# A change to a kernel

A Trainium2 kernel in raw Bass. Each change is traced through the code before it is run; then its result is given, and at the end why.

## The inputs

From the reference program:

~~~python
D_MODEL = 1024
BATCH = 1
SEQ = 256
DEPTH = 2
N_EVEN = (DEPTH + 1) // 2
N_ODD = DEPTH // 2
D_HYENA = D_MODEL // 2
HYENA_ORDER = 2
SHORT_CONV = 3
FILTER_EMB = 33
FILTER_ORDER = 64
DECAY_FAST_PCT = 0.3
DECAY_SLOW_PCT = 1.5
DECAY_TARGET = 1e-2
HEAD_DIM = 64
N_Q_HEADS = (D_MODEL - D_HYENA) // HEAD_DIM
N_KV_HEADS = 2
WINDOW = 128
BLOCK = 128
D_IN0 = (HYENA_ORDER + 1) * D_HYENA + (N_Q_HEADS + 2 * N_KV_HEADS) * HEAD_DIM
RWKV_HEAD = 64
RWKV_HEADS = D_MODEL // RWKV_HEAD
LORA_W = 64
LORA_A = 64
LORA_G = 160
GN_EPS = 64e-5
D_FF = 2816
NORM_EPS = 1e-6
kernel_name = 'hybrid_hyena_swa_rwkv7_macaron_encoder'
~~~

The reference program's inputs, by name, type and shape:

~~~text
x: float32 [1, 256, 1024]
ffn1_norm: float32 [2, 1024]
ffn1_wg: float32 [2, 1024, 2816]
ffn1_wu: float32 [2, 1024, 2816]
ffn1_wd: float32 [2, 2816, 1024]
mix_norm: float32 [2, 1024]
ffn2_norm: float32 [2, 1024]
ffn2_wg: float32 [2, 1024, 2816]
ffn2_wu: float32 [2, 1024, 2816]
ffn2_wd: float32 [2, 2816, 1024]
ab_w_in: float32 [1, 1024, 2304]
ab_conv_w: float32 [1, 3, 1536]
ab_conv_b: float32 [1, 1536]
hy_f1_w: float32 [1, 33, 64]
hy_f1_b: float32 [1, 64]
hy_f2_w: float32 [1, 64, 64]
hy_f2_b: float32 [1, 64]
hy_f3_w: float32 [1, 64, 64]
hy_f3_b: float32 [1, 64]
hy_f4_w: float32 [1, 64, 1024]
hy_sin_freq: float32 [1, 64]
hy_bias: float32 [1, 512]
attn_q_norm: float32 [1, 64]
attn_k_norm: float32 [1, 64]
attn_sink: float32 [1, 8]
ab_w_out: float32 [1, 1024, 1024]
rw_mu: float32 [1, 6, 1024]
rw_w_r: float32 [1, 1024, 1024]
rw_w_k: float32 [1, 1024, 1024]
rw_w_v: float32 [1, 1024, 1024]
rw_w_o: float32 [1, 1024, 1024]
rw_w0: float32 [1, 2, 1024]
rw_w1: float32 [1, 2, 1024, 64]
rw_w2: float32 [1, 2, 64, 1024]
rw_a0: float32 [1, 2, 1024]
rw_a1: float32 [1, 2, 1024, 64]
rw_a2: float32 [1, 2, 64, 1024]
rw_g1: float32 [1, 1024, 160]
rw_g2: float32 [1, 160, 1024]
rw_k_k: float32 [1, 1024]
rw_k_a: float32 [1, 1024]
rw_r_k: float32 [1, 16, 64]
rw_ln_w: float32 [1, 1024]
rw_ln_b: float32 [1, 1024]
~~~

## The kernel

This version passes the check below. Parts that the changes do not touch are left out, as marked.

~~~python
import math
from contextlib import ExitStack
import numpy as np
import concourse.bass as bass
from concourse import mybir
P = 128
C = 1024
L = 256
CT = C // P
F = 2816
FT = F // P
HT = 4
NQ, NKV, HD = 8, 2, 64
LORA_G = 160
CH = 64
NCH = L // CH
NU = 2 * NCH
BLK = CT * P
# ... lines 19 to 21 left out
IN_STEPS, OUT_STEPS, RKV_STEPS, O_STEPS = 6, 3, 10, 4
# ... lines 23 to 30 left out
S_RKV = S_FFN[2] + FFN_STEPS
S_O = S_RKV + RKV_STEPS
S_FFN[3] = S_O + O_STEPS
STEPS = S_FFN[3] + FFN_STEPS
OUT_AT = [(0, 0), (0, 1), (0, 2), (1, 0), (1, 1), (2, 0), (2, 1), (2, 2)]
O_AT = [(0, 2), (1, 0), (1, 1), (1, 2), (2, 0), (2, 1), (3, 0), (3, 1)]
def blocks_in(s):
# ... lines 38 to 40 left out
    return {S_OUT + 1: 2, S_O + 2: 2, S_O + 3: 2}.get(s, 3)
# ... lines 42 to 50 left out
LEVELS = [2, 4, 8, 16, 32]
ARENA = 18390
_cn = [("ones", P), ("ident", P), ("istack", CH), ("blockones", P), ("sel", CT * 16), ("selt", CT * P), ("perm", P),
       ("first", 2 * CH), ("first_incl", 4 * CH), ("strict_incl", 2 * P), ("level", len(LEVELS) * 2 * CH), ("reset", L)]
# ... lines 55 to 69 left out
def build(nc, io):
# ... lines 71 to 77 left out
    with ctx:
# ... lines 79 to 87 left out
        raw = sb("raw", [P, 2, 3 * BLK])
        w_offset = nc.sbuf_base
        WH = sb("WH", [P, 2, 3 * BLK], f32r)
        WL = sb("WL", [P, 2, 3 * BLK], f32r)
# ... lines 92 to 101 left out
        scan = nc.alloc_sbuf_tensor_at("scan", [P, 4 * 3 * BLK], fp32, offset=w_offset)
        scan3 = nc.alloc_sbuf_tensor_at("scan3", [P, 4 * L], fp32, offset=p_offset)
        scan2 = nc.alloc_sbuf_tensor_at("scan2", [P, 2 * CT * L], fp32, offset=h_offset)
        gu_bank = ctx.enter_context(nc.psum_tensor("gu_bank", [P, 2, 2, 512], fp32))
        bank = [gu_bank[:, i // 2, i % 2, :] for i in range(4)]
# ... lines 107 to 138 left out
        def parts(s):
            n = blocks_in(s) if isinstance(s, int) else 3
            return ((n - 1) * BLK, n * BLK) if n > 1 else (BLK // 2, BLK)
        def split_hi(act, s, slot=None, uses=None, whole=True):
# ... lines 143 to 145 left out
            act.wait_ge(blocks_done, 3 * s - 3) if not (isinstance(s, int) and s < 2) else None
            nc.scalar.activation(WH[:, slot, :cut], raw[:, slot, :cut], ACT.Copy).then_inc(hi_ready, 1)
            if whole:
                split_hi_last(s, slot)
        def split_hi_last(s, slot):
            cut, end = parts(s)
            nc.scalar.activation(WH[:, slot, cut:end], raw[:, slot, cut:end], ACT.Copy).then_inc(hi_last, 1)
# ... lines 153 to 190 left out
        def three(out_ap, lo_off, slot, xh, xl, start, stop, rows=slice(0, P), m=P, **kw):
            wh = WH[rows, slot, lo_off:lo_off + m]
            wl = WL[rows, slot, lo_off:lo_off + m]
            nc.tensor.matmul(out_ap, wh, xh, start=start, stop=False, **kw)
            nc.tensor.matmul(out_ap, wh, xl, start=False, stop=False, **kw)
            return nc.tensor.matmul(out_ap, wl, xh, start=False, stop=stop, **kw)
        def project(out_ap, slot, b, inp=None, wait=None):
            xh, xl = inp if inp is not None else (HH, HL)
            for k in range(CT):
                if wait is not None:
                    wait(k)
                last = three(out_ap, b * BLK + k * P, slot, xh[:, k, :], xl[:, k, :], k == 0, k == CT - 1)
# ... lines 203 to 205 left out
        def both_k(n, out, slot, b, k):
            w, x = b * BLK + k * P, hslot(n, k)
# ... lines 208 to 214 left out
        def pe_down(pe, slot, b, par_, first, last=False):
            for m in range(CT):
                dst = DN[m // 2][:, (m % 2) * L:(m % 2) * L + L]
                w = b * BLK + m * P
                a, c_ = PH[:, par_, :], PL[:, par_, :]
                ins = three(dst, w, slot, a, c_, first and m % 2 == 0, last, skip_group_check=True)
# ... lines 221 to 263 left out
        def pe_ffn(pe, n, s0, q0):
# ... lines 265 to 269 left out
            def step(f, o, first=False):
# ... lines 271 to 286 left out
            step(2, 0, first=True)
            with pe.Fori(0, (FT - 4) // 2) as i:
                for u in range(2):
                    step(2 * i + (3 + u), (1 + u) % 2)
            step(FT - 1, (FT - 1) % 2)
# ... lines 292 to 302 left out
        def act_norm_in(act, n, gain):
# ... lines 304 to 306 left out
            for k in range(CT):
                if n and k % 2 == 0:
                    act.wait_ge(x_ready, 4 * (n - 1) + k // 2 + 1)
                nc.scalar.activation(HH[:, hslot(n, k), :], X[:, k, :], ACT.Copy, scale=pcol(gain[0], gain[1] + k))\
# ... lines 311 to 355 left out
        def glue_tiles(f, o):
            if isinstance(f, int) and f == 0:
                return gus[0], prod[:, 0, :]
            return gu_bank[:, o, :, 0:L], gu_bank[:, o, 0, 0:L]
        def act_ffn(act, n, s0, q0):
# ... lines 361 to 364 left out
            def copy(f, o):
                act.wait_ge(blocks_done, 3 * s0 + 3 * f + 2)
                nc.scalar.activation(gus[o], gu_bank[:, o, :, L:2 * L], ACT.Copy).then_inc(gx_ready, 1)
            def rest(f, o):
# ... lines 369 to 373 left out
                nc.scalar.activation(PH[:, o, :], product, ACT.Copy).then_inc(ph_ready, 1)
# ... lines 375 to 418 left out
        def dve_ffn(dve, n, s0, q0, own):
# ... lines 420 to 429 left out
            def rest(f, o):
                if isinstance(f, int) and f == 0:
# ... lines 432 to 637 left out
        def act_filter_out(act):
            act.wait_ge(flt_mm, 5)
            for n in range(4):
                last = nc.scalar.activation(HRI[:, n // 2, n % 2, :], DN[n][:, :], ACT.Copy)
# ... lines 642 to 686 left out
        def half(b, m):
            return b[:, (m % 2) * L:(m % 2) * L + L]
        def pe_mix0(pe):
            n = 1
            pe.wait_ge(rest_full, 32)
            def proj_k(j, k):
                s, b = S_IN + j // 3, j % 3
                return three(ub(j), b * BLK + k * P, s % 2, HH[:, k, :], HL[:, k, :], k == 0, k == CT - 1)
# ... lines 695 to 722 left out
            def spread():
                pe.wait_ge(rec_ready, 1)
                for j in range(5):
                    last = nc.tensor.matmul(half(BCAST[j], j), selt[:, j, :], RN[:, 1, :], start=True, stop=True)
# ... lines 727 to 736 left out
            def scores(h):
# ... lines 738 to 745 left out
                for a in range(2):
                    last = nc.tensor.matmul(half(bank[4], a), QN[r, h // 2, a * P:(a + 1) * P], kn, start=True, stop=True)
# ... lines 748 to 806 left out
            def out(k, m):
                b = (0 if k >= HT else 4) + m // 2
                xh, xl = (AH[:, k - HT, :], AL[:, k - HT, :]) if k >= HT else (HH[:, k, :], HL[:, k, :])
                step, at = OUT_AT[b]
                return three(half(OUTB[m // 2], m), at * BLK + (m % 2 * HT + k % HT) * P, (S_OUT + step) % 2, xh, xl,
# ... lines 812 to 850 left out
        def act_mix0(act):
# ... lines 852 to 856 left out
            def first(j):
                act.wait_ge(blocks_done, 3 * S_IN + j + 1)
                A(u_home(j), ub(j), ACT.Copy).then_inc(first_copied, 1)
# ... lines 860 to 863 left out
            def probs(h):
                act.wait_ge(pt_done, h + 1)
                A(PT[:, h % 2, :, :], bank[5][:, :].rearrange("p (b q) -> p b q", b=2), ACT.Copy).then_inc(pt_ready, 1)
# ... lines 867 to 871 left out
            def values(t):
                act.wait_ge(pv_done, 2 * t + 2)
                A(AH[:, t, :], bank[2][:, 0:L], ACT.Copy).then_inc(mix_hh, 1)
            for j in range(18):
# ... lines 876 to 883 left out
                if j == 7:
                    act.wait_ge(vt_done, 1)
                    A(VT[:, :, :], bank[7][:, 0:2 * P].rearrange("p (a c) -> p a c", a=2), ACT.Copy).then_inc(vt_ready, 1)
                if j == 9:
                    act.wait_ge(ks_done, 1)
                    A(KN[:, 1, :], bank[7][:, 0:L], ACT.Copy).then_inc(ks_ready, 1)
                if j in (10, 12, 14, 16):
                    c = (j - 10) // 2
                    act.wait_ge(zt_done, c + 1)
                    A(ZT[:, :, c * P:(c + 1) * P], bank[3][:, 0:L].rearrange("p (a k) -> p a k", a=2), ACT.Copy)\
# ... lines 894 to 909 left out
        def act_mixed(act, t, base=0):
            act.wait_ge(ym_ready, base + t + 1)
            nc.scalar.activation(HH[:, t, :], ymix[:, t % 2, :], ACT.Copy).then_inc(mix_hh, 1)
# ... lines 913 to 916 left out
        def dve_mix0(dve, own):
# ... lines 918 to 946 left out
            def norm():
                dve.wait_ge(bc_done, 1)
                for j in range(5):
                    if j < 4:
                        stt(out=QN[:, j, :], in0=UQ[:, j, :], scalar=pcol("q_gain"), in1=half(BCAST[j], j), op0=ALU.mult,
                            op1=ALU.mult).then_inc(qn_ready, 1)
                    else:
                        own(ts(UQ[:, j, :], UQ[:, j, :], pcol("k_gain"), HD ** -0.5, ALU.mult, ALU.mult))
                        own.settle()
                        tt(KN[:, 0, :], UQ[:, j, :], half(BCAST[j], j), ALU.mult).then_inc(qn_ready, 1)
# ... lines 957 to 1035 left out
        AG = place(2 * CT * L)
# ... lines 1037 to 1053 left out
        odd = [[scan[:, (2 * n + 1) * 3 * BLK:(2 * n + 2) * 3 * BLK], 3 * BLK, 0] for n in range(2)]
        odd.append([raw[:, 1, :], 3 * BLK, 0])
# ... lines 1056 to 1061 left out
        def per_unit(n=NU, w=CH, pools=None):
            return splace(n * w, pools).rearrange("p (u s) -> p u s", s=w)
        def pair(n=NU, w=CH):
# ... lines 1065 to 1067 left out
        AR = [per_unit(NU, 2 * CH, pools).rearrange("p u (i t) -> p u i t", i=2) for pools in (front, fixed)]
        BQ = pair(NU, 2 * CH)
# ... lines 1070 to 1077 left out
        T0 = splace(NCH * CH, odd[1:2]).rearrange("p (q c s) -> p q c s", q=2, c=2)
        ABD = splace(NU * CH + 2 * CH, odd[2:])
        zpools = [[scan3, 4 * L, 0]] + odd + fixed
        XL = [splace(NCH * CH, odd[2:] if n < 3 else odd[1:2]).rearrange("p (q c s) -> p q c s", q=2, c=2)
              for n in range(len(LEVELS))]
        ZB = splace(NU * CH // 2, zpools).rearrange("p (q z c s) -> p q z c s", q=2, z=2, c=2)
# ... lines 1084 to 1090 left out
        GH, GL = sb("GH", [P, 2, L], f32r), sb("GL", [P, 2, L], f32r)
# ... lines 1092 to 1110 left out
        tm_ready, rb_ready, bo_done, bo_read = sem("tm_ready"), sem("rb_ready"), sem("bo_done"), sem("bo_read")
        kd_ready, al_ready, be_ready, vc_ready = sem("kd_ready"), sem("al_ready"), sem("be_ready"), sem("vc_ready")
        tr_done, tr_ready, a_done, a_ready = sem("tr_done"), sem("tr_ready"), sem("a_done"), sem("a_ready")
        aq_done, aq_read, bq_done, abd_ready = sem("aq_done"), sem("aq_read"), sem("bq_done"), sem("abd_ready")
        xl_ready, z_done, zb_ready, d_done, t_ready, t0_ready = (
            sem(n) for n in "xl_ready z_done zb_ready d_done t_ready t0_ready".split())
# ... lines 1117 to 1122 left out
        g_done, gt_ready, gn_n = sem("g_done"), sem("gt_ready"), sem("gn_n")
# ... lines 1124 to 1136 left out
        def pe_row_block(pe, slot, b, outs, i, k, wait=None):
            pe.wait_ge(mx_hl, i + 1)
            for m in range(CT):
                if wait is not None and m % 2 == 0:
                    wait(m // 2)
                last = three(pair_half(outs, m), b * BLK + m * P, slot, HH[:, i % 4, :], HL[:, i % 4, :],
                             k == 0 and m % 2 == 0, k == CT - 1, skip_group_check=True)
            last.then_inc(blocks_done, 1)
        def pe_lora_in(pe, slot, b, k):
            for u in range(2):
                j = 2 * k + u
                pe.wait_ge(xt_hl, j + 1)
                for m, i in enumerate((0, 1, 2, 2)):
                    last = three(pair_half(LB, m), b * BLK + (4 * u + m) * P, slot, TH[:, j % 4, i, :], TL[j // 2 % 2][:, u, i, :],
                                 j == 0 and m % 2 == 0, j == CT - 1, skip_group_check=True)
            last.then_inc(blocks_done, 1)
        def pe_lora_out(pe, slot, b, k):
            for m in range(4):
                for i in range(2):
                    for z in range(2):
# ... lines 1157 to 1165 left out
                        last = three(x_bank(q), b * BLK + (4 * i + m) * P, slot, PH[r, i, :], PL[r, i, :], True, True, rows=r)
# ... lines 1167 to 1169 left out
        def pe_mix1(pe):
# ... lines 1171 to 1206 left out
            for i in range(NCH):
                pe_r_whole(pe, CT - 1, 1, i)
# ... lines 1209 to 1212 left out
                pe_y(pe, CT - 1, 1, i)
# ... lines 1214 to 1233 left out
        def late_cols(a, n, q, c=None):
            b, at, w = LEVELS[n], q * TS + (c or 0) * CH, 2 * CH if c is None else CH
            a = a[:, at + b:at + b + 2 * (ZS - b)].rearrange("p (z x) -> p z x", z=2)[:, :, 0:w]
            return a.rearrange("p z (k h b) -> p z k h b", h=2, b=b)[:, :, :, 0, :]
        def early_cols(a, n, at, w, zs):
            b = LEVELS[n]
            a = a[:, at:at + 2 * (zs + b)].rearrange("p (z x) -> p z x", z=2)[:, :, 0:w]
            return a.rearrange("p z (k h b) -> p k z h b", h=2, b=b)[:, :, :, 0, :]
        def both_dirs(dst, n, w, x):
            for h in range(2):
                r = slice(HD * h, HD * h + HD)
                last = nc.tensor.matmul(dst[r], w[r], x[r], start=True, stop=True)
            return last
        def at64(n, w=CH):
            return slice(n * w, (n + 1) * w)
        def pe_bonus(pe, t):
            pe.wait_ge(rb_ready, t + 1)
            nc.tensor.matmul(bank[7][:, 0:L], blockones, RB, start=True, stop=True).then_inc(bo_done, 1)
        def pe_tr_wait(pe, t, n):
            if n:
                pe.wait_ge(tr_ready, 3 * t + n)
# ... lines 1255 to 1257 left out
        def pe_tr(pe, p, n, cs):
            src = (VC, by_unit(KD[p]), by_unit(BB[p]))[n]
            for c in cs:
                last = heads(bank[7], at64(c), src[:, c], istack)
            return last
        def pe_r_wait(pe, t, i):
# ... lines 1264 to 1266 left out
            else:
                pe.wait_ge(tr_ready, 3 * t + 3)
                pe.wait_ge(t_ready, 12 * t + 12)
                pe.wait_ge(a_ready, 2 * t + 2)
        def pe_r(pe, p, i, z, value):
            u = units(i)[z]
            if value:
                return heads(bank[4], at64(z), BQ[p][:, u, 0:CH], VTK[p][:, u % NCH], start=i == 0)
            return heads(bank[4], at64(z), AR[p][:, u, 0], SCH[i % 2][:, z], stop=False)
        def pe_r_whole(pe, t, p, i):
            pe_r_wait(pe, t, i)
            for z in range(2):
                if i:
                    pe_r(pe, p, i, z, False)
                last = pe_r(pe, p, i, z, True)
            last.then_inc(r_done, 1)
        def pe_u(pe, t, i):
            pe.wait_ge(r_ready, 4 * t + i + 1)
            if i == 0:
                pe.wait_ge(qf_ready, 2 * t + 2)
            for z, u in enumerate(units(i)):
                last = heads(bank[4], at64(2 + z), t_unit(QF, z, u % NCH), RCH[:, z])
            last.then_inc(uu_done, 1)
        def pe_s(pe, t, p, i):
            if i == NCH - 1:
                return
            pe.wait_ge(uu_ready, 4 * t + i + 1)
            if i:
                heads(bank[4], slice(4 * CH, 6 * CH), istack, SCH[i % 2].rearrange("p z v -> p (z v)"), stop=False)
            for z, u in enumerate(units(i)):
                dst, cols = bank[4], at64(4 + z)
                heads(dst, cols, KTK[p][:, u], VTK[p][:, u % NCH], start=i == 0, stop=False)
                last = heads(dst, cols, BTK[p][:, u], UCH[:, z], start=False, stop=i == 0 or z == 1)
            last.then_inc(s_done, 1)
        def pe_y(pe, t, p, i):
            if i == 0:
                pe.wait_ge(yt_ready, t + 1)
                pe.wait_ge(gn_c, t) if t else None
                pe.wait_ge(gn_root, 1) if t == CT - 2 else None
                pe.wait_ge(bs_ready, t + 1)
                for c in range(NCH):
                    heads(bank[6], at64(c), VTK[p][:, c], BSUM[:, c], start=c == 0, stop=False)
            pe.wait_ge(uu_ready, 4 * t + i + 1)
            for z, u in enumerate(units(i)):
                c = u % NCH
                if i:
                    heads(bank[6], at64(c), SCH[i % 2][:, z], AR[p][:, u, 1], start=False, stop=False)
                last = heads(bank[6], at64(c), UCH[:, z], AQ[p][:, u], start=False, stop=i == NCH - 1 and z == 1)
            last.then_inc(y_done, 1)
        ZBANK, DBANK, BQBANK = (bank[0], bank[2]), (bank[1], bank[3]), (bank[5], bank[7])
        def pe_tile(pe, t, p, chunks, ahead):
            q = 1 - p
            beta, kappa = by_unit(BB[p]), by_unit(KD[p])
# ... lines 1320 to 1336 stand in the diff
            else:
                pe.wait_ge(a_ready, 2 * t)
                pe.wait_ge(bo_read, t)
                pe.wait_ge(gt_ready, t) if t > 1 else None
            for z in range(2):
                for c in range(NCH):
                    u = z * NCH + c
                    last = heads(BQBANK[z], at64(c, P), kappa[:, u], both(p, u))
                last.then_inc(bq_done, 1)
            def of_chunk(a, n, c):
                return a.rearrange("p (z c s) -> p c z s", z=2, c=2)[:, c].rearrange("p z (k b) -> p z k b", b=LEVELS[n])
            def zee(n, j, c):
                return both_dirs(of_chunk(ZBANK[j][:, 0:P], n, c), n, XL[n][:, j, c], late_cols(T1, n, j, c))
            def zee_wait(n, z):
                pe.wait_ge(xl_ready, 10 * t + 2 * n + z + 1)
# ... lines 1352 to 1363 stand in the diff
                if step and n:
                    pe_r_wait(pe, t - 1, n)
                zee_wait(n, 0)
                for c in range(2):
                    last = zee(n, 0, c)
                    if step and n:
                        for value in (False, True):
                            r = pe_r(pe, q, n, c, value)
                last.then_inc(z_done, 1)
                if step and n:
                    r.then_inc(r_done, 1)
                zee_wait(n, 1)
                if not ahead and n == 0:
                    pe_ss(pe, bank[6], range(CT - 2))
                if n in (1, 2):
                    pe_tr_wait(pe, t, n)
# ... lines 1380 to 1412 stand in the diff
            A, cp = nc.scalar.activation, ACT.Copy
            if part == 0:
                if not (isinstance(t, int) and t == 0):
                    act.wait_ge(al_ready, 2 * t)
                for z in range(2):
                    last = A(KAT[:, z * L:(z + 1) * L], tile_of(AG, t, z), ACT.Identity,
                             bias=small[:, bass.ds(24 + t, 1)], scale=par[:, bass.ds(COL["k_a"] + t, 1)])
                last.then_inc(ka_ready, 1)
            elif part == 1:
                if not (isinstance(t, int) and t == 0):
                    act.wait_ge(tr_done, 3 * t - 2)
                A(VC[:, :, :], tile_of(V, t).rearrange("p (c s) -> p c s", c=NCH), cp).then_inc(vc_ready, 1)
                act.wait_ge(c_ready, t + 1)
                if not (isinstance(t, int) and t == 0):
                    act.wait_ge(be_ready, 2 * t)
                A(E1[:, :], CE[:, :], ACT.Exp, scale=-DECAY).then_inc(e_ready, 1)
                A(E3[:, :], CI[:, :], ACT.Exp, scale=DECAY).then_inc(e_ready, 1)
            elif part == 2:
                act.wait_ge(kd_ready, t + 1)
                A(E2[:, :], CI[:, :], ACT.Exp, scale=-DECAY).then_inc(e_ready, 1)
        def act_etot(act, t, p):
            A = nc.scalar.activation
            ci = CI[:, :].rearrange("p (z c t) -> p z c t", z=2, c=NCH)
            for z in range(2):
                last = A(etot[p][:, z * NCH:(z + 1) * NCH], ci[:, z, :, (CH - 1) if z == 0 else 0], ACT.Exp, scale=-DECAY)
            last.then_inc(e_ready, 1)
        def act_tr(act, t, p, n):
            act.wait_ge(tr_done, 3 * t + n + 1)
            dst = (VTK, KTK, BTK)[n][p]
            src = bank[7][:, 0:(NCH if n == 0 else NU) * CH].rearrange("p (c s) -> p c s", s=CH)
            nc.scalar.activation(dst[:, :, :], src, ACT.Copy).then_inc(tr_ready, 1)
        def act_s(act, t, p, i):
            if i == NCH - 1:
                return
            act.wait_ge(s_done, 3 * t + i + 1)
            for z, u in enumerate(units(i)):
                nc.scalar.activation(SCH[(i + 1) % 2][:, z, :], bank[4][:, at64(4 + z)], ACT.Copy, scale=etot[p][:, u:u + 1])\
                    .then_inc(s_ready, 1)
        def act_tile(act, t, p, chunks, ahead):
            A, cp, q = nc.scalar.activation, ACT.Copy, 1 - p
            for j in range(2):
                act.wait_ge(a_done, 2 * t + j + 1)
                A(ABD[:, j * L:(j + 1) * L], ZBANK[j][:, 0:L], cp).then_inc(abd_ready, 1)
            if ahead:
                act_operands(act, t + 1, 0)
            if chunks:
                act.wait_ge(e_ready, 4 * t)
            for n in range(len(LEVELS)):
                step = chunks and n < NCH
                for j in range(2):
                    act.wait_ge(z_done, 10 * t + 2 * n + j + 1)
                    A(ZB[:, j].rearrange("p z c s -> p (z c s)"), ZBANK[j][:, 0:P], cp).then_inc(zb_ready, 1)
                if not ahead and n == 0:
# ... lines 1466 to 1468 left out
                if step:
                    act_s(act, t - 1, q, n)
                if ahead and n in (2, 3):
                    act_operands(act, t + 1, n - 1)
                if ahead and n == 3:
                    act_etot(act, t + 1, q)
                if not ahead and n == 3:
                    act_high(act, 0)
            for j in range(2):
                act.wait_ge(t_ready, 12 * t + 10 + j - 1)
                keep = [early_cols(a, len(LEVELS) - 1, j * TS, 2 * CH, ZS) for a in (QF, T1)]
# ... lines 1480 to 1488 left out
        def dve_sums_in_chunk(dve, own, t):
            if not (isinstance(t, int) and t == 0):
# ... lines 1491 to 1505 left out
        def dve_kb(dve, own, t, p):
            tt = nc.vector.tensor_tensor
            dve.wait_ge(ka_ready, t + 1)
            if not (isinstance(t, int) and t < 2):
                dve.wait_ge(tr_done, 3 * t - 3)
            for z in range(2):
                own(tt(BB[p][:, z * L:(z + 1) * L], tile_of(AG, t, z), tile_of(KK, t), ALU.mult))
                ins = tt(KD[p][:, z * L:(z + 1) * L], KAT[:, z * L:(z + 1) * L], tile_of(K, t), ALU.mult)
                if z == 0:
                    own(ins)
            ins.then_inc(kd_ready, 1)
        def dve_rb(dve, t):
            dve.wait_ge(tm_ready, t + 1)
            nc.vector.scalar_tensor_tensor(out=RB, in0=tile_of(R, t), scalar=par[:, bass.ds(COL["r_k"] + t, 1)], in1=TMPK,
                                           op0=ALU.mult, op1=ALU.mult).then_inc(rb_ready, 1)
        def dve_bonus(dve, t):
            dve.wait_ge(bo_done, t + 1)
            dve.wait_ge(kd_ready, t + 1)
            nc.vector.scalar_tensor_tensor(out=tile_of(K, t), in0=bank[7][:, 0:L], scalar=0.5, in1=tile_of(V, t),
                                           op0=ALU.mult, op1=ALU.mult).then_inc(bo_read, 1)
        def dve_alpha(dve, t, p):
            c4 = lambda a: a.rearrange("p (c t) -> p c t", c=NCH)
            dve.wait_ge(e_ready, 4 * t + 1)
            for z in range(2):
                ins = nc.vector.scalar_tensor_tensor(out=AR[p][:, z * NCH:(z + 1) * NCH, 0, :], in0=c4(tile_of(KK, t)),
                                                     scalar=-1.0, in1=c4(E1[:, z * L:(z + 1) * L]), op0=ALU.mult, op1=ALU.mult)
            ins.then_inc(al_ready, 1)
            dve.wait_ge(e_ready, 4 * t + 3)
            for z in range(2):
                ins = nc.vector.tensor_tensor(AR[p][:, z * NCH:(z + 1) * NCH, 1, :], c4(tile_of(R, t)),
                                              c4(E2[:, z * L:(z + 1) * L]), ALU.mult)
            ins.then_inc(al_ready, 1)
        def dve_rc(dve, t, i):
            dve.wait_ge(r_done, 4 * t + i + 1)
            nc.vector.tensor_copy(RCH[:, :, :], bank[4][:, 0:P].rearrange("p (z v) -> p z v", z=2)).then_inc(r_ready, 1)
        def dve_uc(dve, t, i):
            dve.wait_ge(uu_done, 4 * t + i + 1)
            nc.vector.tensor_copy(UCH[:, :, :], bank[4][:, P:2 * P].rearrange("p (z v) -> p z v", z=2)).then_inc(uu_ready, 1)
        def dve_yt(dve, t):
            dve.wait_ge(y_done, 4 * t + 4)
            dve.wait_ge(rb_ready, t + 1)
            nc.vector.tensor_scalar(tile_of(R, t), bank[6][:, 0:L], 1.0, None, ALU.mult).then_inc(yt_ready, 1)
        def dve_tile(dve, t, p, chunks, ahead, own):
            tt, q = nc.vector.tensor_tensor, 1 - p
            eye = istack.rearrange("p (o s) -> p o s", o=1).broadcast_to([P, NCH, CH])
            def units_of(b):
                return b[:, :].rearrange("p (c s) -> p c s", c=NCH)
            def dir_mask(at):
                m = ccols("first_incl", 2 * CH, at).rearrange("p (z o s) -> p z o s", z=2, o=1)
                return m.broadcast_to([P, 2, 2, CH])
            def split(a):
                return a.rearrange("p z (c s) -> p z c s", c=2)
            def quarter(b, i):
                return b[:, :].rearrange("p (z c i s) -> p z c i s", z=2, c=2, i=2)[:, :, :, i, :]
            def turned(n, j, ready):
                dve.wait_ge(t_ready, ready)
                mine = early_cols(T1, n, j * TS, 2 * CH, ZS)
                nc.vector.transpose(T0[:, j].rearrange("p c s -> p (c s)"), mine).then_inc(t0_ready, 1)
            for j in range(2):
# ... lines 1565 to 1570 stand in the diff
                tt(split(t_chain(T1, j)), split(t_chain(T1, j)), eye.rearrange("p (z c) s -> p z c s", z=2), ALU.add)\
# ... lines 1572 to 1585 stand in the diff
                    dve_rc(dve, t - 1, n)
                for z in range(2):
                    if z == 0 and step:
# ... lines 1589 to 1595 stand in the diff
                        turned(n + 1, z, 12 * t + 2 * n + z + 3)
                    else:
                        tt(late_cols(QF, n, z), t1, step_, ALU.add).then_inc(t_ready, 1)
                if ahead and n == 0:
                    dve_sums_in_chunk(dve, own, t + 1)
                if ahead and n == 1:
                    dve_sums_past_chunk(dve, own, t + 1)
                if not ahead and n == 0:
                    dve_head_rec(dve, 0)
                if not ahead and n == 2:
                    dve_normal(dve, own, 0)
                if ahead and n == 2:
                    dve_kb(dve, own, t + 1, q)
                if n == 3:
                    if chunks:
                        dve_yt(dve, t - 1)
                    dve_bonus(dve, t)
                    if ahead:
                        dve_alpha(dve, t + 1, q)
                if ahead and n == 4:
                    dve_rb(dve, t + 1)
            if not ahead:
                dve_low(dve, 0)
            if t:
                dve_center(dve, t - 1)
        def pool_mix0(pool):
            def gate(c):
                pool.wait_ge(cz_ready, 2 * c + 2)
                nc.gpsimd.tensor_tensor(UC[:, 8 + c, :], UC[:, 8 + c, :], UC[:, 4 + c, :], ALU.mult).then_inc(z_ready, 1)
            for s in range(1, 4):
                split_last(pool, S_IN + s, order=s == 1)
            gate(0)
            split_last(pool, S_IN + 4)
            gate(1)
            split_last(pool, S_IN + 5)
            gate(2)
            gate(3)
            for s in range(S_OUT, S_FFN[1]):
                split_last(pool, s)
        def pool_last(pool):
            pool.wait_ge(qf_ready, 2 * CT)
            pool.wait_ge(t_ready, 12 * CT)
            for b, hi, lo in ((1, hi_ready, lo_ready), (2, hi_last, lo_last)):
                c = slice(b * BLK, (b + 1) * BLK)
                pool.wait_ge(hi, S_O + 2)
                pool.wait_ge(lo, S_O + 1)
                nc.gpsimd.tensor_tensor(WL[:, 1, c], raw[:, 1, c], WH[:, 1, c].bitcast(fp32), ALU.subtract).then_inc(lo, 1)
            for s in range(S_O + 2, S_FFN[3]):
                split_last(pool, s)
        def pool_operands(pool, t, p, part):
            g = nc.gpsimd.tensor_tensor
# ... lines 1647 to 1650 left out
            else:
                if not (isinstance(t, int) and t == 0):
# ... lines 1653 to 1656 left out
        def pool_tile(pool, t, p, ahead):
            for n in range(len(LEVELS)):
                for z in range(2):
                    if n == 0:
                        pool.wait_ge(abd_ready, 2 * t + z + 1)
                    elif n == 1:
                        pool.wait_ge(t_ready, 12 * t + 2)
                    mine = early_cols(ABD, n, z * L, 2 * CH, 2 * CH)
                    turns = lambda a: a.rearrange("p (k z b) -> p k z b", z=2, b=LEVELS[n])
# ... lines 1666 to 1670 left out
            nc.gpsimd.tensor_tensor(BSUM[:, :, :], BQ[p][:, 0:NCH, CH:P], BQ[p][:, NCH:NU, CH:P], ALU.add).then_inc(bs_ready, 1)
            if ahead:
                for part in range(2):
                    pool_operands(pool, t + 1, 1 - p, part)
        def act_mix1(act):
            A, cp = nc.scalar.activation, ACT.Copy
# ... lines 1677 to 1714 left out
            for n in range(2, RKV_STEPS):
# ... lines 1716 to 1736 left out
                if n == 8:
# ... lines 1738 to 1741 left out
                    A(GH[:, :, :], GS[:, :, :], cp).then_inc(lr_hi, 1)
# ... lines 1743 to 1751 left out
            act.wait_ge(blocks_done, 3 * S_O)
# ... lines 1753 to 1756 left out
            def act_step(t, p, c, a):
                act_tile(act, t, p, c, a)
                if not c:
                    next_hi(act, S_O)
# ... lines 1761 to 1767 left out
        def dve_mix1(dve, own):
# ... lines 1769 to 1849 left out
                if n < 6:
                    for j in (2 * n - 4, 2 * n - 3):
                        mix_triple(j)
                if n == 6:
                    dve.wait_ge(kk_ss, 1)
                    ts(KSQ[0:16, 0, :], KB[2][0:16, 0:L], 1e-24, None, ALU.max).then_inc(kk_max, 1)
            dve.wait_ge(lr_ready, 2)
            dve_prefix(dve, own, 0)
            dve.wait_ge(lr_hi, 3)
            tt(GL[:, :, :], GS[:, :, :], GH[:, :, :].bitcast(fp32), ALU.subtract).then_inc(lr_lo, 1)
            dve.wait_ge(k_read, 4)
            for j in range(CT):
                dve.wait_ge(kk_bc, 2 * (j // 2) + 2)
                own(stt(out=KK[:, j * L:(j + 1) * L], in0=K[:, j * L:(j + 1) * L], scalar=pcol("k_k", j),
                        in1=pair_half(XB, j), op0=ALU.mult, op1=ALU.mult))
            own.settle()
            V_.memset(small[:, 36:37], 0.0).then_inc(yt_ready, 1)
            V_.memset(small[:, 37:38], 0.0).then_inc(kk_ready, 1)
            dve.wait_ge(lr_ready, 32)
            dve.wait_ge(rp_read, 4)
            dve_kb(dve, own, 0, 0)
            dve_alpha(dve, 0, 0)
            dve.wait_ge(blocks_done, 3 * S_O)
            V_.tensor_copy(V[:, 6 * L:8 * L], VB[3][:, :]).then_inc(vd_read, 1)
            V_.tensor_copy(V[:, 0:2 * L], VB[0][:, :]).then_inc(vd_read, 1)
            dve_rb(dve, 0)
            dve.wait_ge(va_read, 2)
            def dve_step(t, p, c, a):
                dve_tile(dve, t, p, c, a, own)
                if not c:
                    next_lo(dve, S_O)
            tiles(dve_step)
            for i in range(NCH):
                dve_rc(dve, CT - 1, i)
                dve_uc(dve, CT - 1, i)
                if i < NCH - 1:
                    dve_normal(dve, own, i + 1)
                if i == 0:
                    dve_row_low(dve)
                else:
                    dve_low(dve, i)
            dve_groupnorm(dve, own)
        def ytile(j):
            return R[:, j * L:(j + 1) * L]
        def half_bank(bs, j):
            return bs[j // 2][:, (j % 2) * L:(j % 2) * L + L]
        OB = bank[0:4]
        YSQ = LW[:, 0:CT * L].rearrange("p (j t) -> p j t", t=L)
        GT = AG[:, 0:CT * L].rearrange("p (j t) -> p j t", t=L)
        HRN = AG[0:16, CT * L:CT * L + 2 * L].rearrange("p (i t) -> p i t", i=2)
        SPREADB = [bank[n] for n in (5, 5, 7, 5, 7, 5, 7, 5)]
# ... lines 1901 to 1914 stand in the diff
            for j in js:
                pe.wait_ge(gn_sq, j + 1)
                last = nc.tensor.matmul(dst[0:16, 0:L], sel[:, j, :], YSQ[:, j, :], start=j == js[0], stop=j == js[-1])
            last.then_inc(gn_ss, 1)
        def pe_spread(pe, j):
            pe.wait_ge(gn_rec, 1 if j < CT - 2 else 2)
            if j == 2:
                pe.wait_ge(gt_ready, CT)
            elif j:
                pe.wait_ge(gn_n, 1 if j == 1 else 2 if j == 3 else j - 1)
            nc.tensor.matmul(SPREADB[j][:, 0:L], selt[:, j, :], HRN[:, 1, :], start=True, stop=True).then_inc(gn_bc, 1)
        def pe_o(pe, k, ms):
            step, b = O_AT[k]
            s = S_O + step
            if ms[0] == 0:
                pe.wait_ge(mix_hl, CT + k + 1)
                if k == 0:
                    pe.wait_ge(lo_last, S_O + 1)
                elif k == 1:
                    pe.wait_ge(row_lo, 1)
                elif k == 2:
                    pe.wait_ge(lo_ready, S_O + 2)
                elif k == 3:
                    pe.wait_ge(lo_last, S_O + 2)
                else:
                    wait_block(pe, s, b)
            for m in ms:
                last = three(half_bank(OB, m), b * BLK + m * P, s % 2, HH[:, hslot(5, k), :], HL[:, hslot(5, k), :],
                             k == 0 and m % 2 == 0, k == CT - 1, skip_group_check=True)
                if m == CT - 1 and k != 6 or k == CT - 1 and m in (3, 5):
                    last.then_inc(blocks_done, {0: 3, 5: 2}.get(k, 1))
                elif k == CT - 1 and m == 1:
                    last.then_inc(down_first, 1)
        def pe_groupnorm(pe):
            every = range(CT)
            pe_o(pe, 2, every)
            pe_mean(pe, CT - 1)
            pe_spread(pe, 5)
            pe_o(pe, 3, range(4))
            pe_ss(pe, bank[4], (CT - 2, CT - 1))
            pe_o(pe, 3, range(4, CT))
            pe_o(pe, 4, every)
            pe_spread(pe, 6)
            pe_spread(pe, 7)
            for k in (5, 6, 7):
                pe_o(pe, k, every)
        def act_gate(act, t):
# ... lines 1962 to 1970 stand in the diff
        def act_square_y(act, j):
            act.wait_ge(gn_c, j + 1)
            nc.scalar.activation(YSQ[:, j, :], ytile(j), ACT.Square).then_inc(gn_sq, 1)
        def act_head_root(act, n, src):
            act.wait_ge(gn_ss, n + 1)
            nc.scalar.activation(HRN[:, 0, :], src[0:16, 0:L], ACT.Sqrt, bias=eps6[0:16, 1:2], scale=1.0 / HD).then_inc(gn_root, 1)
        def act_high(act, j):
            act.wait_ge(ym_ready, HT + j + 1)
            if j == 0:
                act.wait_ge(al_ready, 2 * CT)
            elif j == 1:
                act.wait_ge(y_done, 4 * (CT - 1))
            elif j == 4:
                act.wait_ge(y_done, 4 * CT)
            nc.scalar.activation(HH[:, hslot(5, j), :], ytile(j), ACT.Copy).then_inc(mix_hh, 1)
        def act_row_high(act, b):
            if b == 0:
                act.wait_ge(raw_full[1], 16 * ((S_O + 1) // 2 + 1))
                act.wait_ge(y_done, 4 * (CT - 1))
                act.wait_ge(d_done, 10 * CT)
            c = slice(b * BLK, (b + 1) * BLK)
            nc.scalar.activation(WH[:, 1, c], raw[:, 1, c], ACT.Copy).then_inc((row_hi, hi_ready, hi_last)[b], 1)
        def act_groupnorm(act):
            next_hi(act, S_O + 2)
            act_high(act, 4)
            act_square_y(act, CT - 1)
            act_head_root(act, 1, bank[4])
            for j in (5, 6, 7):
                act_high(act, j)
            for s in (3, 4):
                next_hi(act, S_O + s)
        def dve_center(dve, j):
            dve.wait_ge(gn_mean, j + 1)
            nc.vector.scalar_tensor_tensor(out=ytile(j), in0=bank[6][:, 0:L], scalar=-1.0 / HD, in1=ytile(j),
                                           op0=ALU.mult, op1=ALU.add).then_inc(gn_c, 1)
        def dve_head_rec(dve, n):
            dve.wait_ge(gn_root, n + 1)
            if n:
                dve.wait_ge(gn_bc, CT - 2)
            nc.vector.reciprocal(HRN[:, 1, :], HRN[:, 0, :]).then_inc(gn_rec, 1)
        def dve_normal(dve, own, j):
            tt, y = nc.vector.tensor_tensor, ytile(j)
            dve.wait_ge(gn_bc, j + 1)
            nc.vector.scalar_tensor_tensor(out=y, in0=y, scalar=pcol("ln_w", j), in1=SPREADB[j][:, 0:L], op0=ALU.mult,
                                           op1=ALU.mult).then_inc(gn_n, 1)
            dve.wait_ge(gn_n, j + 1)
            dve.wait_ge(gn_af, j + 1)
            own(tt(y, y, K[:, j * L:(j + 1) * L], ALU.add))
            own.settle()
            dve.wait_ge(gt_ready, j + 1)
            tt(y, y, GT[:, j, :], ALU.mult).then_inc(ym_ready, 1)
# ... lines 2022 to 2025 left out
        def dve_row_low(dve):
            dve.wait_ge(row_hi, 1)
            dve.wait_ge(qf_ready, 2 * CT)
            dve.wait_ge(t_ready, 12 * CT)
            nc.vector.tensor_tensor(WL[:, 1, 0:BLK], raw[:, 1, 0:BLK], WH[:, 1, 0:BLK].bitcast(fp32), ALU.subtract)\
                .then_inc(row_lo, 1)
        def dve_groupnorm(dve, own):
            dve_normal(dve, own, 4)
            dve_yt(dve, CT - 1)
            dve.wait_ge(lo_ready, S_O + 2)
            next_lo(dve, S_O + 2)
# ... lines 2037 to 2044 left out
            next_lo(dve, S_O + 3)
            next_lo(dve, S_O + 4)
        def dve_o(dve, j):
            bank_done(dve, S_O + 3, 3, j)
# ... lines 2049 to 2051 left out
        def _(sp):
# ... lines 2053 to 2060 left out
            sp.dma_start(raw[:, 0, 0:2 * BLK], stream[0, :, 0:2 * BLK]).then_inc(raw_full[0], 16)
# ... lines 2062 to 2070 left out
            for first, end in ((2, S_O + 1), (S_O + 3, STEPS)):
                if first == S_O + 3:
                    sp.wait_ge(lo_ready, S_O + 1)
                    sp.wait_ge(lo_last, S_O + 1)
                    load(S_O + 2, 0)
                    sp.wait_ge(tr_done, 3 * CT)
                    sp.wait_ge(xl_ready, 10 * CT)
                    sp.wait_ge(z_done, 10 * CT - 4)
                    load(S_O + 1, 1)
# ... lines 2080 to 2127 left out
        def _(pool):
# ... lines 2129 to 2135 left out
            pool.wait_ge(blocks_done, 3 * S_O)
            def pool_step(t, p, c, a):
                pool_tile(pool, t, p, a)
                if not c:
                    split_last(pool, S_O)
# ... lines 2141 to 2166 left out
def _consts():
# ... lines 2168 to 2180 left out
    for z in range(2):
        pair = (t // 2 == s // 2) & ((t > s) if z == 0 else (t < s))
        before = (s < t) if z == 0 else (s > t)
# ... lines 2184 to 2188 left out
        for n, b in enumerate(LEVELS):
# ... lines 2190 to 2218 left out
def _blocks(i):
    st = np.zeros((STEPS, P, 3, BLK), np.float32)
    def col(w, m, width=P):
        b = np.zeros((P, CT, P), np.float32)
        b[:, :, :width] = w[:, m * P:m * P + width].reshape(CT, P, width).transpose(1, 0, 2)
        return b.reshape(P, BLK)
# ... lines 2225 to 2234 left out
    def halves(w, m, half):
        return np.concatenate([col(w, m + u).reshape(P, CT, P)[:, 4 * half:4 * half + 4] for u in range(2)], 1).reshape(P, BLK)
    for b in range(CT):
        step, at = OUT_AT[b]
        st[S_OUT + step, :, at] = halves(i["ab_w_out"][0], 2 * (b % 4), 1 if b < 4 else 0)
    both = lambda w: np.concatenate([w[0], w[1]], axis=-1)
# ... lines 2241 to 2254 left out
    lay(S_O, [g2[:P], g2b])
    for k in range(CT):
        step, at = O_AT[k]
        st[S_O + step, :, at] = i["rw_w_o"][0][k * P:(k + 1) * P]
    return st.reshape(STEPS, P, 3 * BLK)
# ... lines 2260 to 2302 left out
~~~

## The check

Each version is built for the chip and then run in the instruction-level simulator with its race detector on. The run must end, and the outputs must be finite and agree with the reference within bounds. A version can fail by a data race, a semaphore race, a deadlock, NaN or inf, wrong values, a read of memory that it has not written, or a refusal by the build. The simulator fills memory that was never written with NaN and refuses most reads of bytes that still belong to an earlier tile.

## Change 1, to the kernel above

~~~diff
--- before.py
+++ after.py
@@ -1320,17 +1320,21 @@
             pe.wait_ge(al_ready, 2 * t + 2)
             pe.wait_ge(be_ready, 2 * t + 1)
             if not (isinstance(t, int) and t == 0):
-                pe.wait_ge(t_ready, 12 * t)
+                pe.wait_ge(aq_read, 2 * t)
             for j in range(2):
                 for n in range(4):
                     u = n // 2 * NCH + 2 * j + n % 2
                     last = heads(DBANK[j], at64(n, P), beta[:, u], both(p, u))
                 last.then_inc(aq_done, 1)
             for j in range(2):
+                if not (isinstance(t, int) and t == 0):
+                    pe.wait_ge(t_ready, 12 * t - 1 + j)
                 for n in range(4):
                     u = n // 2 * NCH + 2 * j + n % 2
                     last = heads(ZBANK[j], at64(n), AR[p][:, u, 0], beta[:, u])
                 last.then_inc(a_done, 1)
+            if chunks:
+                pe_r_whole(pe, t - 1, q, 0)
             pe.wait_ge(be_ready, 2 * t + 2)
             if isinstance(t, int) and t == 0:
                 pe.wait_ge(va_read, 2)
@@ -1352,12 +1356,10 @@
                 pe.wait_ge(t_ready, 12 * t + 2 * n + z + 1)
             def update(n, z):
                 pe.wait_ge(zb_ready, 10 * t + 2 * n + z + 1)
-                if n == 0:
-                    pe.wait_ge(aq_read, 2 * t + z + 1)
                 pe.wait_ge(t0_ready, 10 * t + 2 * n + z + 1)
                 for c in range(2):
                     zb = ZB[:, z, :, c, :].rearrange("p z (k b) -> p z k b", b=LEVELS[n])
-                    last = both_dirs(of_chunk(DBANK[z][:, P:L], n, c), n, T0[:, z, c], zb)
+                    last = both_dirs(of_chunk(ZBANK[z][:, L:L + P], n, c), n, T0[:, z, c], zb)
                 last.then_inc(d_done, 1)
             for n in range(len(LEVELS)):
                 step = chunks and n < NCH
@@ -1380,33 +1382,29 @@
                 for c in range(2):
                     last = zee(n, 1, c)
                     if n in (1, 2):
-                        tr = pe_tr(pe, p, n, range(4 * c, 4 * c + 4))
+                        pe_tr(pe, p, n, range(2 * c, 2 * c + 2))
                 last.then_inc(z_done, 1)
-                if n in (1, 2):
-                    tr.then_inc(tr_done, 1)
-                if step and n == 0:
-                    pe_r_whole(pe, t - 1, q, 0)
+                if n == 3:
+                    pe.wait_ge(tr_ready, 3 * t + 3)
+                    pe_bonus(pe, t)
+                if n == 4 and t:
+                    pe_gate(pe, t, ahead)
+                    pe_mean(pe, t - 1)
                 if step:
                     pe_u(pe, t - 1, n)
                 update(n, 0)
                 if n == 0:
                     pe_tr_wait(pe, t, 0)
                     pe_tr(pe, p, 0, range(NCH)).then_inc(tr_done, 1)
+                if n in (1, 2):
+                    pe_tr(pe, p, n, range(NCH, NU)).then_inc(tr_done, 1)
                 if step:
                     pe_s(pe, t - 1, q, n)
-                if n == 3:
-                    if step:
-                        pe_y(pe, t - 1, q, n)
-                    pe.wait_ge(tr_ready, 3 * t + 3)
-                    pe_bonus(pe, t)
                 update(n, 1)
-                if step and n < 3:
+                if step:
                     pe_y(pe, t - 1, q, n)
                 if not ahead and n in (2, 4):
                     pe_spread(pe, n // 2 - 1)
-            if t:
-                pe_mean(pe, t - 1)
-                pe_gate(pe, t)
         def tile_of(a, j, z=0, n=1):
             return a[:, bass.ds(z * CT * L + j * L, L)]
         def act_operands(act, t, part):
@@ -1565,6 +1563,7 @@
                 dve.wait_ge(aq_done, 2 * t + j + 1)
                 if t:
                     dve.wait_ge(qf_ready, 2 * t + j - 1)
+                    dve.wait_ge(t_ready, 12 * t + j - 1)
                 own(tt(split(t_chain(T1, j)), quarter(DBANK[j], 0), dir_mask(0), ALU.mult))
             own.settle()
             for j in range(2):
@@ -1572,14 +1571,14 @@
                     .then_inc(t_ready, 1)
             for j in range(2):
                 turned(0, j, 12 * t + j + 1)
+            if chunks:
+                dve_rc(dve, t - 1, 0)
             for j in range(2):
                 aq = AQ[p].rearrange("p (z q c) s -> p q z c s", z=2, q=2)[:, j]
                 tt(aq, quarter(DBANK[j], 1), dir_mask(2 * CH), ALU.mult).then_inc(aq_read, 1)
             for z in range(2):
                 dve.wait_ge(bq_done, 2 * t + z + 1)
                 tt(BQ[p][:, z * NCH:(z + 1) * NCH, :], units_of(BQBANK[z]), mask("strict_incl", z), ALU.mult).then_inc(a_ready, 1)
-            if chunks:
-                dve_rc(dve, t - 1, 0)
             for n in range(len(LEVELS)):
                 step = chunks and n < NCH
                 if step and n:
@@ -1589,7 +1588,7 @@
                         dve_uc(dve, t - 1, n)
                     dve.wait_ge(d_done, 10 * t + 2 * n + z + 1)
                     dve.wait_ge(t_ready, 12 * t + 2 * n + z + 1)
-                    step_ = DBANK[z][:, P:L].rearrange("p (z k b) -> p z k b", z=2, b=LEVELS[n])
+                    step_ = ZBANK[z][:, L:L + P].rearrange("p (z k b) -> p z k b", z=2, b=LEVELS[n])
                     t1 = late_cols(T1, n, z)
                     if n < len(LEVELS) - 1:
                         tt(t1, t1, step_, ALU.add).then_inc(t_ready, 1)
@@ -1901,14 +1900,15 @@
         def pe_mean(pe, j):
             pe.wait_ge(yt_ready, j + 2)
             nc.tensor.matmul(bank[6][:, 0:L], blockones, ytile(j), start=True, stop=True).then_inc(gn_mean, 1)
-        def pe_gate(pe, t):
-            pe.wait_ge(bo_read, t + 1)
+        def pe_gate(pe, t, ahead):
+            if not ahead:
+                pe.wait_ge(bo_read, t + 1)
             if t == 1:
                 pe.wait_ge(lr_lo, 3)
                 pe.wait_ge(lo_ready, S_O + 1)
             for j in ((0, 1) if t == 1 else (t,)):
                 for i in range(2):
-                    last = three(half(bank[7], j if t == 1 else 0), i * BLK + j * P, S_O % 2, GH[:, i, :], GL[:, i, :],
+                    last = three(half(bank[5 if ahead else 7], j if t == 1 else 0), i * BLK + j * P, S_O % 2, GH[:, i, :], GL[:, i, :],
                                  i == 0, i == 1)
                 last.then_inc(g_done, 1)
         def pe_ss(pe, dst, js):
@@ -1962,9 +1962,9 @@
             A = nc.scalar.activation
             act.wait_ge(g_done, t + 1)
             if t == 1:
-                A(GT[:, 0:2, :], bank[7][:, :].rearrange("p (j t) -> p j t", t=L), ACT.Copy).then_inc(gt_ready, 2)
+                A(GT[:, 0:2, :], bank[5][:, :].rearrange("p (j t) -> p j t", t=L), ACT.Copy).then_inc(gt_ready, 2)
             else:
-                A(GT[:, t, :], bank[7][:, 0:L], ACT.Copy).then_inc(gt_ready, 1)
+                A(GT[:, t, :], bank[5 if t < CT - 1 else 7][:, 0:L], ACT.Copy).then_inc(gt_ready, 1)
             for j in ((t - 1, t) if t == CT - 1 else (t - 1,)):
                 act.wait_ge(bo_read, j + 1)
                 A(K[:, j * L:(j + 1) * L], K[:, j * L:(j + 1) * L], ACT.Identity, bias=pcol("ln_b", j)).then_inc(gn_af, 1)
~~~

### Trace

1. The hunks, in order.
 - pe_tile head: the DBANK (banks 1, 3) write gate changes from `t_ready` 12t to `aq_read` 2t. ZBANK (banks 0, 2) writes gain `t_ready` 12t-1+j. `pe_r_whole(t-1, q, 0)` moves ahead of BQ.
 - update: its destination moves from `DBANK[z][:, P:L]` to `ZBANK[z][:, L:L+P]`, and the `aq_read` wait goes.
 - Level loop: bank 7 transposes are regrouped, bonus, gate and mean move earlier, and `pe_y` goes after `update(n, 1)`.
 - dve_tile: adds a `t_ready` wait before T1, moves `dve_rc(t-1, 0)` up, and re-points `step_`.
 - pe_gate/act_gate: bank 5 while `ahead`, else bank 7. `bo_read` is waited on only for bank 7.

2. Do the new columns fit, and do they touch live data? gu_bank is `[P, 2, 2, 512]` fp32, so each bank[i] is one 2 KiB bank. Columns 256..383 lie inside it. `a_done` fills columns 0..255 and zee columns 0..127. All these matmuls are complete groups, so a `start` that clears bits in the bank loses no partial sum. The data regions are disjoint.

3. Sharing bank 0 or 2 among PE, ACT and DVE is the collision risk: the Trainium skill's PSUM page says that two engines on one bank and quadrant collide even at disjoint columns.
 - PE update(n,z) waits `zb_ready` 10t+2n+z+1, which is the ACT copy out of the same ZBANK[z].
 - DVE reads after `d_done` 10t+2n+z+1.
 - The next PE write there is zee(n+1,z), and `zee_wait` requires `t_ready` 12t+2(n+1)+z+1 = 12t+2n+z+3.
 - DVE's two initial increments bring 12t+2, so the add for (n,z) brings exactly 12t+2n+z+3, for example 12t+3 at (0,0).
 - ACT's next read needs `z_done` of that zee.
 The three engines take turns. While z=0 is updated, ACT may still read z=1, which is another bank.

4. Tile boundary. Level 4 brings 12t+11 and 12t+12. In the next tile, numbered t, ZBANK[j] waits `12 * t - 1 + j`, which is the last DVE read of that same bank. For t=1 the values are 11 and 12. For t=7 they are 83 and 84. This closes.

5. Does starting aq early overwrite DBANK? Its readers are now only quarter 0 and quarter 1. Quarter 0 is settled by `own.settle()` before quarter 1, and each quarter-1 read increments `aq_read`, two per tile. Waiting 2t covers all earlier tiles. Since updates left DBANK, the wait removed from `update` has nothing to guard.

6. Does anything lean on the old chain `aq_done` implies `t_ready` 12t?
 - T1 is rewritten by DVE after `qf_ready` 2t+j-1 (the ACT copies) and the new `t_ready` 12t+j-1. The latter was produced earlier in DVE's own stream, so it cannot block.
 - PE's last read of T1, zee(4,1), precedes update(4,0) in MATMUL order, so the `d_done` that DVE consumed covers it.
 - ABD[0] is rewritten after `a_done`, hence after `t_ready` 12t-1. That implies update(4,0), which follows zee(4,1), which had waited for Pool's last `xl_ready`. Pool has therefore finished with both halves of ABD.

7. Is the earlier `pe_r_whole` circular with the moved `dve_rc`?
 - PE needs `tr_ready` 3t, `t_ready` 12t and `a_ready` 2t, all made in tile t-1, and increments r_done to 4(t-1)+1.
 - DVE waits for that before quarter 1. PE needs nothing from DVE after T1 on the way there, since the aq and a matmuls also rest on tile t-1 events. No cycle.
 - Bank 4's former readers: `dve_uc(t-2, 3)` is covered by the `uu_ready` wait in `pe_y`, and its counterpart reads lie earlier. RCH's last PE reader is covered by the `uu_done` DVE waited on.
 - AQ[p] is written later in DVE's order than `dve_yt(t-2)`, which had waited for all four y_done of its reader.

8. Transposes: for n in (1, 2), c=0 gives units 0,1 and c=1 gives 2,3, then `range(NCH, NU)` gives 4..7 with `tr_done`. All eight are covered once. The increment now sits behind update(n,0), needing `zb_ready` and `t0_ready`, and before `pe_s`. The zb copies are earlier in ACT's stream and do not need `tr_done`; T0 of level n comes from DVE level n-1. The lines holding the `act_tr` calls are left out. On the printed lines no wait on the way to this increment depends on it.

9. Bonus at n=3 waits `tr_ready` 3t+3 and `rb_ready` t+1. The first follows the level-2 copies, the second the preceding tile (or the setup at t=0). It now precedes `pe_y(t-1, q, 3)`. Does `dve_alpha(t + 1, q)` then overwrite AR[q] too soon? DVE runs `dve_yt(t - 1)` first, waiting `y_done` 4(t-1)+4, so no.

10. `pe_y` accumulates in bank 6 over n=0..3. `pe_mean`, with `start=True`, is at n=4, after the last `pe_y`, and waits `yt_ready` t+1. The setup memset gives 1 and `dve_yt(t-1)` brings t+1. DVE reaches that after level 3, needing update(3,1) and `pe_y` at n=3, both issued before PE blocks. No deadlock for t=1, 4 or 7.

11. Gate in bank 5. DVE's read of BQBANK[0] precedes its level-0 adds; PE has waited `t_ready` 12t+3 by zee(1,0), so the bank is free at n=4. The next BQ write waits `gt_ready` t for t>1: gate 1 adds two, later gates one, so after tile t-1 the count is t (2 at tile 2, 7 at tile 7). At t=1 ACT reads all of bank 5 and PE wrote both halves there. Tiles 2..6 use bank 5 on both sides.

12. Last tile: `ahead` is false, PE writes bank 7 and ACT reads bank 7, as `t < CT - 1` fails. PE waits `bo_read` 8, given by `dve_bonus(7)` after level 3. On the way DVE passes `dve_normal(0)`, which needs `pe_spread(0)` at PE's n=2, already issued. Bank 5 stays free for spreads 0 and 1, and spread 2 in bank 7 waits `gt_ready` CT. In earlier tiles bank 7 is protected for the next BQ by `bo_read` t.

13. Dropping `bo_read` from the bank-5 gates: act_gate still waits `bo_read` j+1 before altering K. GT overlays AG of tile t; its readers ended with `kd_ready` t+1, waited on by ACT in `act_operands`. The final pe_o writes to banks 0..3 follow in left-out order, but `pe_r_wait` for CT-1 demands `t_ready` 12·CT, the last read of the moved columns.

14. Weighing: no fault found in the printed lines. The riskiest new access is DVE's read of ZBANK[z] beside PE's zee and ACT's copy. It is closed by `pe.wait_ge(t_ready, 12 * t + 2 * n + z + 1)` within the tile and by `12 * t - 1 + j` across tiles. Next is the gate in bank 5, closed by `gt_ready`. Left-out lines in act_tile and pool_tile are the remaining uncertainty. The forecast is that the version passes.

Verdict before the run: it passes the check (chance of passing: 83 in 100).

### Result

The version passed the check. It also gave the right result on a Trainium2 chip.

## Why change 1 passed

A near version failed with a data race:

~~~text
PsumBankConflict: PSUM bank conflict (core 0): PE WRITE(gu_bank) and the earlier DVE READ(gu_bank) both use PSUM bank 0, partitions 0-31, and nothing orders them: the earlier instruction is DVE instruction #793 and engine PE is only synchronized with DVE instructions through #792.
Prior Instruction I-9708 : DVE TensorTensor wait:S[t_ready]>=9 out=[dt.float32@arena_set+16944:[[18390, 128], [160, 2], [64, 2], [1, 32]]] in=[dt.float32@scan_49_set+9248:[[12288, 128], [160, 2], [64, 2], [1, 32]], dt.float32@gu_bank_set+256:[[2048, 128], [1, 128]]] op=AluOpType.add  update:S[t_ready]++1
[cut]
~~~

From that version to this one:

~~~diff
--- before.py
+++ after.py
@@ -1328,4 +1328,6 @@
                 last.then_inc(aq_done, 1)
             for j in range(2):
+                if not (isinstance(t, int) and t == 0):
+                    pe.wait_ge(t_ready, 12 * t - 1 + j)
                 for n in range(4):
                     u = n // 2 * NCH + 2 * j + n % 2
@@ -1562,4 +1564,5 @@
                 if t:
                     dve.wait_ge(qf_ready, 2 * t + j - 1)
+                    dve.wait_ge(t_ready, 12 * t + j - 1)
                 own(tt(split(t_chain(T1, j)), quarter(DBANK[j], 0), dir_mask(0), ALU.mult))
             own.settle()
~~~

The change moves the update results into `ZBANK[z][:, L:L + P]`, so DVE's last read of `gu_bank` in a tile is now in the banks that PE fills at the start of the next tile. The top gate now waits for `aq_read` in place of `t_ready` 12t; `aq_read` counts DBANK reads and says nothing about that add. The new line `pe.wait_ge(t_ready, 12 * t - 1 + j)` covers it. Two setup increments plus one per add make the level-4 adds values 12t+11 and 12t+12 of their own tile. The next tile waits for exactly these, bank by bank: 11 and 12 for t=1.

The near version lacked that line (and DVE's own wait before T1, which does not order PE). Its message names DVE I-9708, `wait:S[t_ready]>=9`, reading `gu_bank_set+256`. The wait is 12·0+2·4+0+1, so this is the tile-0 add of level 4, z=0, in bank 0, columns 256 on. PE was ordered only through DVE #792, while the unordered read is #793. The printed message names no writing matmul; likely it is tile 1's first `a_done` matmul on `ZBANK[0]`. The rule is the message's own, and the Trainium skill's PSUM page agrees: a bank and quadrant collide even at disjoint columns, so the separate columns (0 to 255 written, 256 to 383 read) did not help. The near version on a chip: not run.

The trace in hindsight. The forecast was right. Step 4 decided it, on the count built in step 3: 11 and 12 for t=1, 83 and 84 for t=7, each the value of the last add on that same bank. Steps 7, 8 and 13 rested partly on left-out lines (the condition in `pe_r_wait`, the `act_tr` calls, the order of the last `pe_o` calls), and step 2 on the unseen body of `heads`. The pass settles those doubts for the checked run, along with the left-out parts of act_tile and pool_tile. The right result on the chip is a separate observation.

To carry over. When a result moves into another PSUM bank, find the last reader of that bank in one iteration and check that the next iteration's first write is ordered after that reader, as by a wait on its increment here, even if the columns are disjoint.
